# A change to a kernel

A Trainium2 kernel in Tile for eight cores. Each change is traced through the code before it is run; then its result is given, and at the end why.

## The inputs

From the reference program:

~~~python
D_MODEL = 1024
BATCH = 1
SEQ = 256
DEPTH = 1
DEC_BATCH = 1
DEC_SEQ = 2048
PAST_LEN = 512
GRID_W = 64
N_HEADS_GLA = 4
HEAD_DK = 128
HEAD_DV = 256
GLA_KDIM = N_HEADS_GLA * HEAD_DK
GLA_VDIM = N_HEADS_GLA * HEAD_DV
GATE_RANK = 16
GATE_NORM = 16.0
CHUNK = 64
N_FGROUPS = 4
FGROUP_CH = 128
FOURIER_DIM = N_FGROUPS * FGROUP_CH
ROPE_BASE = 10000.0
EPS = 1e-6
IN_DIM = 2 * GLA_KDIM + 2 * GLA_VDIM + 2 * GATE_RANK + 2 * FOURIER_DIM + 2 * D_MODEL
kernel_name = "hybrid_gla_fnet_diffusion_step"
_drawn_inputs = setup_float32
def setup_float32(seed: int = 0) -> dict:
    key = jax.random.key(0)
    ks = jax.random.split(key, 24)
    f32 = jnp.float32
    nrm = lambda k, shape, s: jax.random.normal(k, shape, f32) * s
    st_shape = (DEC_BATCH, DEPTH, N_HEADS_GLA, HEAD_DK, HEAD_DV)
    return {
        "x_prompt": nrm(ks[0], (BATCH, SEQ, D_MODEL), 1.0),
        "x_sample": nrm(ks[1], (DEC_BATCH, DEC_SEQ, D_MODEL), 1.0),
        "state_gla_fwd": nrm(ks[2], st_shape, 1.0),
        "state_gla_bwd": nrm(ks[3], st_shape, 1.0),
        "c": nrm(ks[4], (DEC_BATCH, D_MODEL), 1.0),
        "c_ctx": nrm(ks[5], (D_MODEL,), 1.0),
        "w_ada": nrm(ks[6], (DEPTH, D_MODEL, 3 * D_MODEL), 0.5 * D_MODEL ** -0.5),
        "b_ada": nrm(ks[7], (DEPTH, 3 * D_MODEL), 0.02),
        "norm_g": 1.0 + nrm(ks[8], (DEPTH, D_MODEL), 0.02),
        "w_in": nrm(ks[9], (DEPTH, D_MODEL, IN_DIM), D_MODEL ** -0.5),
        "w_alpha_fwd": nrm(ks[10], (DEPTH, GATE_RANK, GLA_KDIM), GATE_RANK ** -0.5),
        "b_alpha_fwd": nrm(ks[11], (DEPTH, GLA_KDIM), 0.02),
        "w_alpha_bwd": nrm(ks[12], (DEPTH, GATE_RANK, GLA_KDIM), GATE_RANK ** -0.5),
        "b_alpha_bwd": nrm(ks[13], (DEPTH, GLA_KDIM), 0.02),
        "gla_norm_g": 1.0 + nrm(ks[14], (DEPTH, HEAD_DV), 0.02),
        "w_four": nrm(ks[15], (DEPTH, N_FGROUPS, FGROUP_CH, FGROUP_CH), FGROUP_CH ** -0.5),
        "w_proj_a": nrm(ks[16], (DEPTH, GLA_VDIM, D_MODEL), GLA_VDIM ** -0.5),
        "w_proj_b": nrm(ks[17], (DEPTH, FOURIER_DIM, D_MODEL), FOURIER_DIM ** -0.5),
        "w_out": nrm(ks[18], (DEPTH, D_MODEL, D_MODEL), D_MODEL ** -0.5),
        "final_norm_g": 1.0 + nrm(ks[19], (D_MODEL,), 0.02),
    }
def setup_float32(seed=0):
    import zlib
    import numpy as np
    out = dict(_drawn_inputs(seed))
    spreads = {}
    factors = {'state_gla_fwd': 8.0,
     'state_gla_bwd': 8.0,
     'b_alpha_fwd': 5.591,
     'b_alpha_bwd': 5.597,
     'gla_norm_g': 8.0,
     'final_norm_g': 2.835}
    for name, (base, spread) in spreads.items():
        noise = np.random.default_rng([zlib.crc32(name.encode()), seed]).standard_normal(out[name].shape)
        drawn = base * np.exp(spread * noise) if base else spread * noise
        out[name] = __import__('jax').numpy.asarray(drawn.astype(out[name].dtype))
    for name, factor in factors.items():
        out[name] = (out[name] * factor).astype(out[name].dtype)
    return out
def setup_inputs():
    return {k: jnp.asarray(v).astype(jnp.bfloat16) for k, v in setup_float32(0).items()}
~~~

## The kernel

This version passes the check below. Parts that the changes do not touch are left out, as marked.

~~~python
import math
import ml_dtypes
import numpy as np
from concourse import bass, mybir
from concourse.libnrt import (
    PhysicalAddress,
    get_dma_mask_from_physical,
    logical_to_physical_core_id,
)
F32 = mybir.dt.float32
BF = mybir.dt.bfloat16
U16 = mybir.dt.uint16
ACT = mybir.ActivationFunctionType
ALU = mybir.AluOpType
POOL = mybir.EngineType.Pool
SP = mybir.EngineType.SP
PE = mybir.EngineType.PE
ACTE = mybir.EngineType.Activation
DVE = mybir.EngineType.DVE
EPS = 1e-6
D = 1024
NB = 9
NT = NB * 128
TT = 288
KC = 8
# ... lines 26 to 41 left out
def _bf(a):
    return np.ascontiguousarray(np.asarray(a, dtype=np.float64).astype(ml_dtypes.bfloat16))
# ... lines 44 to 60 left out
def _rope():
    n_freq = 32
    freqs = 10000.0 ** (-np.arange(n_freq) / n_freq)
    t = np.arange(2048)
    ang = np.stack([(t // 64)[:, None] * freqs, (t % 64)[:, None] * freqs], axis=1)
    c, s = np.cos(ang), np.sin(ang)
    cf = np.stack([c, c], axis=2).reshape(2048, 128)
    sf = np.stack([-s, s], axis=2).reshape(2048, 128)
    tab = np.stack([cf, sf], axis=1)
    return _bf(tab.reshape(2, 8, 128, 2, 128).transpose(0, 2, 1, 3, 4))
def _dft(n, half, cols):
    out = []
    for s in range(2):
        k = 2 * np.arange(cols) + s
        t = np.arange(half)
        ph = 2 * np.pi * ((t[:, None] * k[None, :]) % n) / n
        sc = 1.0 / math.sqrt(n * 128)
        out.append(np.stack([np.cos(ph) * sc, -np.sin(ph) * sc], axis=1))
    return np.stack(out)
def _peer(arm, rank):
    logical = arm.logical - arm.logical % 8 + rank
    phys = logical_to_physical_core_id(logical, arm.node_id_4, trn_type="TRN2")
    mask = get_dma_mask_from_physical(int(arm) % 128, phys)
    return PhysicalAddress.from_phys(phys, node_id=arm.node_id_4), mask
def _pair_masks(arm, me):
    out, used = {}, 0
    for dst in sorted(range(8), key=lambda r: (r // 4 == me // 4, r)):
        pa, m = _peer(arm, dst)
        e = [i for i in range(16) if (m & ~used) >> i & 1][:2]
        mk = sum(1 << i for i in e)
        used |= mk
        out[dst] = (pa, mk)
    return out
EVEN, ODD = [0, 2, 4, 6], [1, 3, 5, 7]
def kernel(tc, ins, outs):
# ... lines 96 to 118 left out
    with (
        tc.tile_pool(name="cst", bufs=1) as P,
        tc.tile_pool(name="big", bufs=5) as BIG,
        tc.tile_pool(name="rot", bufs=2) as R,
        tc.tile_pool(name="dr", bufs=1, space=bass.MemoryType.DRAM) as DR,
        tc.tile_pool(name="ps", bufs=7, space=bass.MemoryType.PSUM) as PS,
        tc.tile_pool(name="px", bufs=1, space=bass.MemoryType.PSUM) as PX,
    ):
        def ps(shape, dt=F32):
            return PS.tile(shape, dt, name="ps", tag="ps")
        def big(shape):
            return BIG.tile(shape, BF, name="big", tag="big")
        def ct(shape, dt, name, tag=None):
            return P.tile(shape, dt, name=name, tag=tag or name)
        def k1(shape, dt, name):
            return R.tile(shape, dt, name=name, tag="k1", bufs=8)
        def row(name):
            return R.tile([128, D], BF, name=name, tag="row", bufs=4)
# ... lines 137 to 139 left out
        xgp = ct([128, 4, KC, 32], BF, "xgp")
        up = ct([128, NT], BF, "up")
        rst = ct([128, 2, 256], BF, "rst")
        oA = [ct([128, 4, 2, 160], BF, "oA0"), ct([128, 4, 2, 128], BF, "oA1")]
        fA = ct([128, 4, 2, 128], BF, "fA")
        fAp = ct([128, 4, 2, 16], BF, "fAp")
        yw = [DR.tile([8, (64, 64, 64, 32, 32)[i], D], BF, name=f"yw{i}") for i in range(5)]
        yp = DR.tile([8, 32, D], BF, name="yp")
        yst = DR.tile([8, 128, 256], BF, name="yst")
        with tc.collective(
            replica_groups=[list(range(8))],
            shared_outs=[
                allr[:], xg0[:], xg1[:], xgp[:], up[:], rst[:], oA[0][:], oA[1][:], fA[:], fAp[:],
                *[y[:] for y in yw], yp[:], yst[:],
            ],
            sems=20,
        ) as cc, tc.manual_schedule(engines={PE, POOL, ACTE, DVE, SP}):
# ... lines 157 to 196 left out
            per = ct([128, 4], F32, "per")
            m0, m1, sgn = per[:, 0:1], per[:, 1:2], per[:, 2:3]
            rope = ct([128, 8, 2, 128], BF, "rope")
            wal = ct([33, 256], BF, "wal")
# ... lines 201 to 203 left out
            def after(inst, dep):
                tc.add_manual_dep(
                    inst.ins if hasattr(inst, "ins") else inst,
                    (dep.ins if hasattr(dep, "ins") else dep).name,
                    mybir.DependencyInfo(mybir.DependencyClass.Sync, mybir.DependencyReason.DATA),
                    reason="order",
                )
# ... lines 211 to 215 left out
            def rsqrt(o, i, scale, np_=128, bias=0.0):
                nc.scalar.activation(o, i, ACT.Ln, bias=epst[0:np_, :], scale=scale)
                nc.scalar.activation(o, o, ACT.Exp, bias=bias, scale=-0.5)
            def warm(n):
                pw_ = ps([128, 512])
                for _ in range(n):
                    nc.tensor.matmul(pw_[:], wz[:, 0:128], wz[:], start=True, stop=True)
            warm(6)
            silT = ct([128, 3, KC, 6], BF, "silT")
            nc.vector.memset(silT[:], 0.0)
# ... lines 226 to 229 left out
            def xsq(b, np_):
                if b == 1:
                    nc.vector.scalar_tensor_tensor(
                        xs_[b][:], xt[b][:], 1.0, xt[b][:], ALU.mult, ALU.mult, accum_out=ss[:, b : b + 1]
                    )
                else:
                    nc.scalar.activation(
                        xs_[b][0:np_, :], xt[b][0:np_, :], ACT.Square, accum_out=ss[0:np_, b : b + 1]
                    )
            def xscale(b, np_):
                nc.vector.tensor_scalar(xs_[b][0:np_, :], xt[b][0:np_, :], rs[0:np_, b : b + 1], None, ALU.mult)
            def xtr(b, np_):
                pt = ps([128, KC, 128], BF)
                for k in range(KC):
                    nc.tensor.transpose(
                        pt[:, k, 0:np_], xs_[b][0:np_, k * 128 : (k + 1) * 128], ident[0:np_, 0:np_]
                    )
                return pt
            def xevac(b, pt, np_):
                a_ = nc.scalar.copy(xh[b][:, 0:4, :], pt[:, 0:4, 0:np_])
                v_ = nc.vector.tensor_copy(xh[b][:, 4:8, :], pt[:, 4:8, 0:np_])
                return a_, v_
            pc_ = ps([128, 16], BF)
            nc.tensor.transpose(pc_[:], crow[0:16, :], ident[0:16, 0:16])
            warm(4)
            esl = ct([128, 16], F32, "esl")
            idf = ct([6, 6], F32, "idf")
# ... lines 257 to 262 left out
            )
            nc.vector.tensor_tensor(ss[:, 0:1], ss0[:, 0:1], ss0[:, 1:2], ALU.add)
            rsqrt(rs[:, 0:1], ss[:, 0:1], 1.0 / D)
            nc.scalar.activation(esl[:], pc_[:], ACT.Exp, scale=-1.0)
# ... lines 267 to 286 left out
            pt0 = xtr(0, 128)
            nc.vector.tensor_scalar(esl[:], esl[:], 1.0, None, ALU.add)
            nc.vector.reciprocal(esl[:], esl[:])
            xevac(0, pt0, 128)
            for j in range(3):
                nc.vector.tensor_tensor(
                    silT[:, j, :, 2 * j : 2 * j + 2], pc_[:].rearrange("p (c k) -> p k c", c=2),
                    esl[:].rearrange("p (c k) -> p k c", c=2), ALU.mult,
                )
            send_x(0, xg0, s_x0, s_xl)
            pr = ps([6, 128])
            for k in range(KC):
                for j in range(3):
                    nc.tensor.matmul(
                        pr[:], silT[:, j, k, :], w_ada[:, k, 128 * j : 128 * (j + 1)],
                        start=k == 0 and j == 0, stop=k == KC - 1 and j == 2,
                    )
            arow = ct([6, 128], F32, "arow")
            gr = nc.vector.tensor_tensor(arow[:], pr[:], b_ada[:], ALU.add)
            for arm in tc.SwitchCoreId([POOL], n=256):
                me = arm.logical % 8
                pm = _pair_masks(arm, me)
                cc.remote_dma_fused(
                    [
                        bass.RemoteDMATransfer(
                            dma_engine_mask=pm[d][1], srcs=[arow[:]],
                            dsts=[bass.Dst(allr[:, me, :], rid=pm[d][0].rid, pnc=pm[d][0].pnc, write_sem=s_ada.sem)],
                        )
                        for d in range(8)
                    ],
                    local_sem=s_adl,
                )
            cc.wait_inc(s_ada, 16, acquire=[allr[:]])
            xsq(1, 128)
            i_ = nc.sync.dma_start(out=w1[:, :, 0:256], in_=w_in[:, :, bass.ds(grp * 256 + 1024, 256)])
            after(i_, gr)
            nc.sync.dma_start(out=w1[:, :, 288:416], in_=w_in[:, :, bass.ds(grp * 128, 128)])
            w1_last = nc.sync.dma_start(out=w1[:, :, 416:544], in_=w_in[:, :, bass.ds(grp * 128 + 512, 128)])
            nc.sync.dma_start(out=rope[:], in_=rope_t[bass.ds(hs, 1)].rearrange("o p b c f -> p (o b) c f"))
            nc.sync.dma_start(out=wal[0:16, 0:128], in_=ins["w_alpha_fwd"][0])
            nc.sync.dma_start(out=wal[16:32, 128:256], in_=ins["w_alpha_bwd"][0])
            nc.sync.dma_start(out=wal[32:33, 0:128], in_=ins["b_alpha_fwd"][:, :])
            nc.sync.dma_start(out=wal[32:33, 128:256], in_=ins["b_alpha_bwd"][:, :])
            warm(5)
            p = ps([128, 16], BF)
            nc.tensor.transpose(p[:], crow[32:48, :], ident[32:48, 32:48])
            nrm = ct([128, 16], F32, "nrm")
            nc.vector.tensor_copy(nrm[:], p[:])
            rsqrt(rs[:, 1:2], ss[:, 1:2], 1.0 / D)
            xscale(1, 128)
            pt1 = xtr(1, 128)
            pa_ = ps([128, 18, 2])
            for r in range(6):
                nc.tensor.matmul(
                    pa_[:, 3 * r : 3 * r + 3, :].rearrange("p j c -> p (j c)"), allr[:, r, :],
                    idf[:], start=True, stop=True,
                )
            sh = ct([128, KC, 2], F32, "sh")
            sca = ct([128, KC, 2], F32, "sca")
            nc.vector.scalar_tensor_tensor(
                sca[:], pa_[:, 8:16, :], 1.0,
                nrm[:, 0:8].rearrange("p (k o) -> p k o", o=1).broadcast_to([128, KC, 2]),
                ALU.add, ALU.mult,
            )
            nc.vector.tensor_copy(sh[:], pa_[:, 0:8, :])
            xsq(2, 32)
            rsqrt(rs[0:32, 2:3], ss[0:32, 2:3], 1.0 / D, 32)
            xscale(2, 32)
            ptp = xtr(2, 32)
            hT = ct([128, KC, NT], BF, "hT")
            hTt = ct([128, KC, TT], BF, "hTt")
            def aff(eng, o, i, k, cnd):
                return eng.tensor_scalar(
                    o, i, sca[:, k, cnd : cnd + 1], sh[:, k, cnd : cnd + 1], ALU.mult, ALU.add
                )
            cc.wait_inc(s_x0, 16, acquire=[xg0[:]])
            for k in range(KC):
                o_ = hT[:, k, 0:1024].rearrange("p (r i t) -> p r i t", r=4, i=2)[:, :, 0, :]
                if k in (2, 4, 7):
                    nc.scalar.activation(
                        o_, xg0[:, :, k, :], ACT.Identity, bias=sh[:, k, 0:1], scale=sca[:, k, 0:1]
                    )
                else:
                    aff(nc.vector, o_, xg0[:, :, k, :], k, 0)
            for i_ in xevac(1, pt1, 128):
                after(i_, w1_last)
            xevac(2, ptp, 32)
            send_x(1, xg1, s_x1)
            send_x(2, xgp, s_xp)
            cc.wait_inc(
                s_adl, 16, acquire_for_writing=[arow[:]],
                block_collective=True,
            )
            cc.wait_inc(s_xl, 16, acquire_for_writing=[xh[0][:]], block_collective=True)
            v_ = ct([128, NB, 256], BF, "v")
            sga = ct([128, NB, 256], BF, "sga")
            sT = ct([128, NB, 128], BF, "sT")
            qg = ct([128, 2, NB, 256], BF, "qg", "xg0")
            qk = qg[:, 0]
            gt = qg[:, 1].rearrange("p b (d f) -> p b d f", d=2)
            rT = ct([33, NB, 128], BF, "rT")
            uo = ct([128, NT], BF, "uo")
            rn = [ct([128, 33], BF, f"rn{i}") for i in range(NB)]
            for t in rn:
                nc.vector.memset(t[:, 32:33], 1.0)
            rn_of = {}
            def bl(t, b0, n, st):
                return t[:, b0 : b0 + (n - 1) * st + 1 : st]
            def main(b):
                pA = ps([128, 288])
                pB = ps([128, 256])
                for k in range(KC):
                    lhs = hT[:, k, b * 128 : (b + 1) * 128]
                    nc.tensor.matmul(pA[:], lhs, w1[:, k, 0:288], start=k == 0, stop=k == KC - 1)
                    nc.tensor.matmul(pB[:], lhs, w1[:, k, 288:544], start=k == 0, stop=k == KC - 1)
                rn_of[b] = rn[b]
                nc.vector.tensor_copy(rn_of[b][:, 0:32], pA[:, 256:288])
                if b < 8:
                    t1 = k1([128, 2, 128], BF, "rt1")
                    t2 = k1([128, 2, 128], BF, "rt2")
                    q2 = pB[:, 0:256].rearrange("p (a f) -> p a f", a=2)
                    nc.vector.tensor_tensor(
                        t1[:], q2, rope[:, b, 0:1, :].broadcast_to([128, 2, 128]), ALU.mult
                    )
                    qv = pB[:, 0:256].rearrange("p (h j f) -> p h j f", j=2, f=32)
                    tv = t2[:].rearrange("p a (h j f) -> p (a h) j f", j=2, f=32)
                    sv = rope[:, b, 1, :].rearrange("p (h j f) -> p h j f", j=2, f=32)
                    for j in range(2):
                        nc.vector.tensor_tensor(
                            tv[:, :, j, :].rearrange("p (a h) f -> p a h f", a=2),
                            qv[:, :, 1 - j, :].rearrange("p (a h) f -> p a h f", a=2),
                            sv[:, :, j, :].rearrange("p (a h) f -> p a h f", a=1).broadcast_to([128, 2, 2, 32]),
                            ALU.mult,
                        )
                    nc.vector.tensor_tensor(
                        qk[:, b, :], t1[:].rearrange("p a f -> p (a f)"),
                        t2[:].rearrange("p a f -> p (a f)"), ALU.add,
                    )
                else:
                    nc.vector.tensor_copy(qk[:, b, :], pB[:, 0:256])
                nc.scalar.copy(v_[:, b, :], pA[:, 0:256])
            def gaunit(bs):
                pg = ps([128, 2, 256])
                for i, b in enumerate(bs):
                    for k in range(KC):
                        nc.tensor.matmul(
                            pg[:, i, :], hT[:, k, b * 128 : (b + 1) * 128], wga[:, k, :],
                            start=k == 0, stop=k == KC - 1,
                        )
                nc.scalar.activation(sga[:, bs[0] : bs[-1] + 1, :], pg[:, 0 : len(bs), :], ACT.Silu)
            def rtr(b):
                pr_ = ps([33, 128], BF)
                nc.tensor.transpose(pr_[:], rn_of[b][:], ident)
                nc.scalar.copy(rT[:, b, :], pr_[:])
            def gates(bs):
                n = len(bs)
                st = bs[1] - bs[0] if n > 1 else 1
                pg = ps([128, 2, 256])
                for i, b in enumerate(bs):
                    nc.tensor.matmul(pg[:, i, :], rT[:, b, :], wal[:], start=True, stop=True)
                ab = R.tile([128, 2, 256], F32, name="gab")
                nc.scalar.activation(ab[:, 0:n, :], pg[:, 0:n, :], ACT.Abs)
                nc.scalar.activation(ab[:, 0:n, :], ab[:, 0:n, :], ACT.Exp, scale=-1.0)
                nc.scalar.activation(ab[:, 0:n, :], ab[:, 0:n, :], ACT.Ln, bias=1.0)
                nc.vector.scalar_tensor_tensor(
                    bl(gt, bs[0], n, st).rearrange("p b d f -> p b (d f)"),
                    pg[:, 0:n, :], 0.0, ab[:, 0:n, :], ALU.min, ALU.subtract,
                )
            def umat(bs):
                n = len(bs)
                st = bs[1] - bs[0] if n > 1 else 1
                pu = ps([128, 4, 128])
                for k in range(KC):
                    mv = bl(hT[:, k, :].rearrange("p (b t) -> p b t", b=NB), bs[0], n, st)
                    nc.tensor.matmul(pu[:, 0:n, :], wu[:, k, :], mv, start=k == 0, stop=k == KC - 1)
                nc.scalar.copy(bl(uo[:].rearrange("p (b t) -> p b t", b=NB), bs[0], n, st), pu[:, 0:n, :])
            qd = [ct([128, NB, 128], BF, f"qd{i}") for i in range(2)]
            ki = [ct([128, NB, 128], BF, f"ki{i}") for i in range(2)]
            ke = [ct([128, NB, 128], BF, f"ke{i}") for i in range(2)]
            px_ = PX.tile([128, 37], F32, name="px")
            px = px_[:, 0:36].rearrange("p (d b e) -> p d b e", d=2, e=2)
            pE_ = px_[:, 36:37]
            def decays(bs):
                n = len(bs)
                st = bs[1] - bs[0] if n > 1 else 1
                b0 = bs[0]
                pq = ps([128, 4, 2, 128], BF)
                for i, b in enumerate(bs):
                    nc.tensor.transpose(pq[:, i, 0, :], qk[:, b, 0:128], ident)
                    nc.tensor.transpose(pq[:, i, 1, :], qk[:, b, 128:256], ident)
                for d in range(2):
                    pc = ps([128, 4, 128])
                    for i, b in enumerate(bs):
                        g = gt[:, b, d, :]
                        pos = b if d == 0 or b == 8 else 7 - b
                        nc.tensor.matmul(pc[:, i, :], g, (M_f, M_b)[d], start=True, stop=True)
                        nc.tensor.matmul(px[:, d, pos, :], g, (X_f, X_b)[d], start=True, stop=True)
                    eq = k1([128, 4, 128], BF, "eq")
                    ek = k1([128, 4, 128], BF, "ek")
                    nc.scalar.activation(eq[:, 0:n, :], pc[:, 0:n, :], ACT.Exp, scale=1.0 / 16)
                    nc.scalar.activation(ek[:, 0:n, :], pc[:, 0:n, :], ACT.Exp, scale=-1.0 / 16)
                    nc.vector.tensor_tensor(bl(qd[d], b0, n, st), pq[:, 0:n, 0, :], eq[:, 0:n, :], ALU.mult)
                    nc.vector.tensor_tensor(bl(ki[d], b0, n, st), pq[:, 0:n, 1, :], ek[:, 0:n, :], ALU.mult)
                    pe = ps([128, 4, 128])
                    nc.tensor.matmul(pe[:, 0:n, :], (L_suf, L_pre)[d], bl(gt[:, :, d, :], b0, n, st), start=True, stop=True)
                    ee = k1([128, 4, 128], BF, "ee")
                    nc.scalar.activation(ee[:, 0:n, :], pe[:, 0:n, :], ACT.Exp, scale=1.0 / 16)
                    nc.vector.tensor_tensor(
                        bl(ke[d], b0, n, st), bl(qk[:, :, 128:256], b0, n, st), ee[:, 0:n, :], ALU.mult
                    )
            csw = ct([128, 256], BF, "csw")
            ua = ct([128, 3 * NT], BF, "ua", "xg1")
            um = ua[:, 0:NT]
            AB = ua[:, NT : 3 * NT].rearrange("p (b c f) -> p b c f", b=NB, c=2)
            fS = ct([128, 1026], BF, "fS")
            fTp = ct([128, 8, 16], BF, "fTp")
            def abmat(b0, n):
                pab = ps([128, 2, 256])
                for i in range(n):
                    nc.tensor.matmul(
                        pab[:, i, :], um[:, (b0 + i) * 128 : (b0 + i + 1) * 128], csw[:], start=True, stop=True
                    )
                cp = nc.scalar.copy if n == 1 else nc.vector.tensor_copy
                cp(AB[:, b0 : b0 + n, :, :].rearrange("p b c f -> p b (c f)"), pab[:, 0:n, :])
            def send_f(src, dst, sem):
                for arm in tc.SwitchCoreId([POOL], n=256):
                    me = arm.logical % 8
                    pm = _pair_masks(arm, me)
                    cc.remote_dma_fused(
                        [
                            bass.RemoteDMATransfer(
                                dma_engine_mask=pm[d][1], srcs=[src(d, me)],
                                dsts=[
                                    bass.Dst(
                                        dst[:, me % 4, me // 4, :], rid=pm[d][0].rid, pnc=pm[d][0].pnc,
                                        write_sem=sem.sem,
                                    )
                                ],
                            )
                            for d in range(8)
                        ]
                    )
# ... lines 529 to 532 left out
            gx = ct([128, 1], BF, "gx")
            gate_x = nc.gpsimd.tensor_copy(gx[:], xg1[:, 0, 0, 0:1])
            for k in range(KC):
                aff(
# ... lines 537 to 539 left out
            def bulk(out, in_, gate=None):
                i_ = nc.sync.dma_start(out=out, in_=in_)
                if gate is not None:
                    after(i_, gate)
            s0 = ct([128, 2, 256], BF, "s0")
            bulk(cst[:, 128:1157], consts[:, 128:1157], gate_x)
            bulk(wfour[:], ins["w_four"][0, 0])
            bulk(per[:], per_t[bass.ds(hs, 1)].rearrange("o p f -> (o p) f"))
            bulk(s0[:, 0, :], ins["state_gla_fwd"][0, 0, 0])
            bulk(s0[:, 1, :], ins["state_gla_bwd"][0, 0, 0])
            dftp = ct([128, 2, 128], BF, "dftp")
            bulk(dftp[:], dftp_t[bass.ds(hs, 1)].rearrange("o p c k -> (o p) c k"))
            selt = ct([6, 6, 128], BF, "selt")
            bulk(selt[:], sel_t[:, :, :])
            fold = ct([128, 2, 128], F32, "fold")
            bulk(fold[:], fold_t[:, :, :])
            bulk(wga[:], w_in[:, :, bass.ds(grp * 256 + 2048, 256)])
            dftu = []
            for u in range(2):
                t = big([128, 4, 2, 512])
                bulk(t[:], dft_t[bass.ds(hs, 1), u].rearrange("o p t c k -> (o p) t c k"))
                dftu.append(t)
            main(4)
            rtr(0)
            rtr(2)
            cc.wait_inc(s_xp, 16, acquire=[xgp[:]])
            for k in range(KC):
                aff(
                    nc.vector, hT[:, k, 1024:1152].rearrange("p (r t) -> p r t", r=4), xgp[:, :, k, :], k, 1
                )
            for k in range(KC):
                aff(nc.gpsimd, hTt[:, k, 0:128], xh[0][:, k, :], k, 0)
                aff(nc.gpsimd, hTt[:, k, 128:160], xh[2][:, k, :], k, 1)
                aff(nc.gpsimd, hTt[:, k, 160:288], xh[1][:, k, :], k, 0)
            main(6)
            umat(ODD)
            umat([8])
            for arm in tc.SwitchCoreId([POOL], n=256):
                pa, m = _peer(arm, (arm.logical % 8) ^ 4)
                cc.remote_dma(
                    up[:], uo[:], remote_sem=s_u, pid=pa.pnc, routing_id=pa.rid, dma_engine_mask=m
                )
            gates([0, 2])
            main(1)
            rtr(4)
            rtr(6)
            main(3)
            gates([4, 6])
            pw = ps([128, 256])
            nc.tensor.matmul(pw[:, 0:128], Ccos, wfour[:], start=True, stop=True)
            nc.tensor.matmul(pw[:, 128:256], Csin, wfour[:], start=True, stop=True)
            nc.vector.tensor_copy(csw[:], pw[:])
            main(5)
            rtr(1)
            decays(EVEN)
            rtr(3)
            cc.wait_inc(s_u, 8, acquire=[up[:]])
            um_inst = nc.vector.scalar_tensor_tensor(um, uo[:], sgn, up[:], ALU.mult, ALU.add)
            wmg = []
            gate = um_inst
            for u in range(4):
                t = big([128, KC, 512])
                bulk(t[:], w_in[:, :, 4128 + 512 * u : 4128 + 512 * (u + 1)], gate)
                gate = None
                wmg.append(t)
            xw = [ct([128, 2, 512], BF, "xw0", "xt0"), ct([128, 512], BF, "xw1")]
            xm = ct([128, 1024], BF, "xm", "xt2")
            xr = ct([128, 2, 256], BF, "xr", "xt1")
            xq, fgq, fgw = xm[:, 0:256], xm[:, 256:512], xm[:, 512:1024]
            for c in range(4):
                cs_ = slice(256 * c, 256 * (c + 1))
                bulk(xq[32 * c : 32 * c + 32, :], ins["x_prompt"][0][:, cs_])
                bulk(
                    fgq[32 * c : 32 * c + 32, :],
                    ins["final_norm_g"][cs_].rearrange("(o d) -> o d", o=1).broadcast_to([32, 256]),
                )
                bulk(
                    xr[32 * c : 32 * c + 32, :, :],
                    ins["x_sample"][0, 192:256, cs_].rearrange("(w t) f -> t w f", w=2),
                )
            for c in range(2):
                cs_ = slice(512 * c, 512 * (c + 1))
                bulk(
                    xw[0][64 * c : 64 * c + 64, :, :],
                    ins["x_sample"][0, 0:128, cs_].rearrange("(w t) f -> t w f", w=2),
                )
                bulk(xw[1][64 * c : 64 * c + 64, :], ins["x_sample"][0, 128:192, cs_])
                bulk(
                    fgw[64 * c : 64 * c + 64, :],
                    ins["final_norm_g"][cs_].rearrange("(o d) -> o d", o=1).broadcast_to([64, 512]),
                )
            wgb = big([128, KC, 512])
            bulk(wgb[:], w_in[:, :, 3616:4128])
            wpb = big([128, 4, D])
            bulk(wpb[:], ins["w_proj_b"][0].rearrange("(k p) n -> p k n", p=128))
            wpa, wo = [], []
            for lst, nm in ((wpa, "w_proj_a"), (wo, "w_out")):
                for u in range(2):
                    t = big([128, KC, 512])
                    bulk(t[:], ins[nm][0].rearrange("(k p) n -> p k n", p=128)[:, :, 512 * u : 512 * (u + 1)])
                    lst.append(t)
            main(7)
            rtr(5)
            main(8)
            rtr(7)
            gates([1, 3])
            abmat(8, 1)
            abmat(0, 2)
            rtr(8)
            abmat(2, 2)
            abmat(4, 2)
            abmat(6, 2)
            gates([5, 7])
            gates([8])
            pfp = ps([128, 128])
            for cs in range(2):
                nc.tensor.matmul(pfp[:], AB[:, 8, cs, :], dftp[:, cs, :], start=cs == 0, stop=cs == 1)
            nc.scalar.copy(fTp[:], pfp[:].rearrange("p (d f) -> p d f", d=8))
            send_f(lambda d, me: fTp[:, d, :], fAp, s_fp)
            pP, pQ = ps([128, 512]), ps([128, 512])
            def dftblk(tb):
                mv = dftu[tb // 4][:, tb % 4]
                nc.tensor.matmul(pP[:], AB[:, tb, 0, :], mv[:, 0, :], start=tb == 0, stop=tb == 7)
                nc.tensor.matmul(pQ[:], AB[:, tb, 1, :], mv[:, 1, :], start=tb == 0, stop=tb == 7)
            for tb in range(4):
                dftblk(tb)
            decays(ODD)
            for tb in range(4, 8):
                dftblk(tb)
            decays([8])
            for tb in range(8):
                nc.tensor.matmul(pE_, AB[:, tb, 0, :], alt, start=tb == 0, stop=tb == 7)
            Qs = R.tile([128, 512], F32, name="Qs", tag="gab")
            nc.scalar.copy(Qs[:], pQ[:])
            nc.vector.tensor_copy(fS[:, 512:513], pE_)
            nc.vector.tensor_tensor(fS[:, 1024:512:-1], pP[:], Qs[:], ALU.subtract)
            nc.vector.tensor_tensor(fS[:, 0:512], pP[:], Qs[:], ALU.add)
            send_f(lambda d, me: fS[:, 128 * d + (me // 4 if d >= 4 else 0) :][:, 0:128], fA, s_f)
            ex = ct([128, 2, NB, 2], F32, "ex")
            nc.scalar.activation(ex[:], px[:], ACT.Exp, scale=1.0 / 16)
            Lm = ct([128, NB, 2, 256], BF, "Lm", "xg1")
            Sb = ct([128, NB, 2, 256], BF, "Sb", "xg0")
            post = ct([128, 8 * NT], BF, "post", "hT")
            oT = [
                post[:, 0:1280].rearrange("p (d h t) -> p d h t", d=4, h=2),
                post[:, 1280 : 2 * NT].rearrange("p (d h t) -> p d h t", d=4, h=2),
            ]
            mT = post[:, 2 * NT : 4 * NT].rearrange("p (k t) -> p k t", k=KC)
            gbs = post[:, 4 * NT : 5 * NT].rearrange("p (g t) -> p g t", g=4)
            fg = post[:, 5 * NT : 6 * NT].rearrange("p (g t) -> p g t", g=4)
            a2s = post[:, 6 * NT : 8 * NT].rearrange("p (k t) -> p k t", k=KC)
            run = [None, None]
            pds = {}
            stt_out = ct([128, 4, 256], BF, "stt_out")
            pdS = ct([128, 2, 256], F32, "pdS")
            def dstates(d, pair):
                pd = ps([128, 2, 256])
                for i, n in enumerate(pair):
                    nc.tensor.matmul(pd[:, i, :], ke[d][:, n, :], v_[:, n, :], start=True, stop=True)
                    pds[d, n] = pd[:, i, :]
            def chain(d, n):
                pos = n if d == 0 else 7 - n
                if run[d] is None:
                    new = k1([128, 256], F32, f"run{d}")
                    nc.vector.tensor_copy(new[:], pds[d, n])
                else:
                    nc.scalar.activation(Lm[:, n, d, :], run[d][:], ACT.Copy, scale=ex[:, d, pos, 0:1])
                    new = k1([128, 256], F32, f"run{d}")
                    nc.vector.scalar_tensor_tensor(
                        new[:], run[d][:], ex[:, d, pos, 1:2], pds[d, n], ALU.mult, ALU.add
                    )
                run[d] = new
                if pos == 7:
                    nc.vector.tensor_copy(stt_out[:, 2 * d, :], new[:])
            def scores(bs):
                n = len(bs)
                b0 = bs[0]
                pS = ps([128, 2, 2, 128])
                for i, b in enumerate(bs):
                    for d in range(2):
                        nc.tensor.matmul(pS[:, i, d, :], ki[d][:, b, :], qd[d][:, b, :], start=True, stop=True)
                o = sT[:, b0 : b0 + n, :]
                nc.vector.tensor_tensor(
                    o, pS[:, 0:n, 1, :],
                    mask_b2.rearrange("p (o f) -> p o f", o=1).broadcast_to([128, n, 128]), ALU.mult,
                )
                nc.vector.copy_predicated(
                    o, mask_f.bitcast(U16).rearrange("p (o f) -> p o f", o=1).broadcast_to([128, n, 128]),
                    pS[:, 0:n, 0, :],
                )
            th = ct([128, 16, TT], BF, "th", "w1")
            def mgunit(obs, lo, n):
                pm = ps([128, len(obs), n])
                for i, ob in enumerate(obs):
                    for k in range(KC):
                        nc.tensor.matmul(
                            pm[:, i, :], wmg[ob // 4][:, k, (ob % 4) * 128 : (ob % 4 + 1) * 128],
                            hTt[:, k, lo : lo + n], start=k == 0, stop=k == KC - 1,
                        )
                nc.scalar.activation(th[:, obs[0] : obs[-1] + 1, lo : lo + n], pm[:], ACT.Tanh, scale=0.5)
            def gbunit(obs, lo, n):
                pm = ps([128, len(obs), n])
                for i, ob in enumerate(obs):
                    for k in range(KC):
                        nc.tensor.matmul(
                            pm[:, i, :], wgb[:, k, ob * 128 : (ob + 1) * 128], hTt[:, k, lo : lo + n],
                            start=k == 0, stop=k == KC - 1,
                        )
                nc.scalar.activation(gbs[:, obs[0] : obs[-1] + 1, lo : lo + n], pm[:], ACT.Silu)
            def grp(n_obs, m):
                return [list(range(i, min(i + m, n_obs))) for i in range(0, n_obs, m)]
            for q in range(4):
                f, bk = (2 * q, 2 * q + 1), (7 - 2 * q, 6 - 2 * q)
                dstates(0, f)
                dstates(1, bk)
                for i in range(2):
                    chain(0, f[i])
                    chain(1, bk[i])
                if q == 0:
                    pd = ps([128, 2, 256])
                    for d in range(2):
                        nc.tensor.matmul(pd[:, d, :], ke[d][:, 8, :], v_[:, 8, :], start=True, stop=True)
                    nc.scalar.copy(pdS[:], pd[:])
                    nc.vector.tensor_copy(stt_out[:, 1, :], pdS[:, 0, :])
                    nc.vector.tensor_copy(stt_out[:, 3, :], pdS[:, 1, :])
                    scores([8])
                scores([2 * q, 2 * q + 1])
                gaunit([2 * q, 2 * q + 1])
            for arm in tc.SwitchCoreId([POOL], n=256):
                me = arm.logical % 8
                pa, m = _peer(arm, me ^ 4)
                lo = 0 if me < 4 else 2
                cc.remote_dma(
                    rst[:], stt_out[:, lo : lo + 2, :], remote_sem=s_st,
                    pid=pa.pnc, routing_id=pa.rid, dma_engine_mask=m,
                )
            cc.wait_inc(s_st, 8, acquire=[rst[:]])
            gaunit([8])
            for o in range(12):
                mgunit([o], 0, TT)
            cdt = ct([128, 2, 9], F32, "cdt")
            cdm = ct([128, 2, 8], F32, "cdm")
            nc.vector.memset(cdt[:, :, 0:1], 1.0)
            for i in range(7):
                nc.vector.tensor_tensor(cdt[:, :, i + 1], cdt[:, :, i], ex[:, :, i, 1], ALU.mult)
            nc.vector.tensor_tensor(cdm[:], cdt[:, :, 0:8], ex[:, :, 0:8, 0], ALU.mult)
            s0m = ct([128, 2, 256], BF, "s0m")
            nc.vector.tensor_scalar(s0m[:, 0, :], s0[:, 0, :], m0, None, ALU.mult)
            nc.vector.tensor_scalar(s0m[:, 1, :], s0[:, 1, :], m1, None, ALU.mult)
            Ini = ct([128, 2, 256], BF, "Ini")
            Inp = ct([128, 2, 256], BF, "Inp")
            fst = ct([128, 2, 256], BF, "fst")
            for d in range(2):
                mk = (m1, m0)[d]
                nc.vector.scalar_tensor_tensor(Ini[:, d, :], rst[:, 0, :], mk, s0m[:, d, :], ALU.mult, ALU.add)
                nc.vector.tensor_scalar(Inp[:, d, :], rst[:, 1, :], mk, None, ALU.mult)
                nc.vector.tensor_scalar(Sb[:, 8, d, :], Inp[:, d, :], ex[:, d, 8, 0:1], None, ALU.mult)
            for n in range(8):
                for d in range(2):
                    pos = n if d == 0 else 7 - n
                    if pos == 0:
                        nc.vector.tensor_scalar(Sb[:, n, d, :], Ini[:, d, :], ex[:, d, 0, 0:1], None, ALU.mult)
                    else:
                        nc.vector.scalar_tensor_tensor(
                            Sb[:, n, d, :], Ini[:, d, :], cdm[:, d, pos : pos + 1], Lm[:, n, d, :], ALU.mult, ALU.add
                        )
            for d in range(2):
                nc.vector.scalar_tensor_tensor(
                    fst[:, d, :], Inp[:, d, :], ex[:, d, 8, 1:2], pdS[:, d, :], ALU.mult, ALU.add
                )
            ssq = ct([128, NB], F32, "ssq")
            ro = ct([128, NB], F32, "ro")
            ogs = {}
            jk = ct([128, 256], BF, "jk")
            ogt = [ct([128, n, 256], BF, f"og{i}", f"xh{i}") for i, n in enumerate((4, 4, 1))]
            def outp(bs):
                n = len(bs)
# ... lines 817 to 875 left out
            def fmul(c0, n, src):
                nc.vector.tensor_tensor(
                    fg[:, :, c0 : c0 + n].rearrange("p g (m s) -> p g s m", s=2), src,
                    gbs[:, :, c0 : c0 + n].rearrange("p g (m s) -> p g s m", s=2), ALU.mult,
                )
            def projb(obs, lo, n):
                pt = ps([128, len(obs), n])
                for i, ob in enumerate(obs):
                    for g in range(4):
                        nc.tensor.matmul(
                            pt[:, i, :], wpb[:, g, ob * 128 : (ob + 1) * 128], fg[:, g, lo : lo + n],
                            start=g == 0, stop=g == 3,
                        )
                a2 = a2s[:, obs[0] : obs[-1] + 1, lo : lo + n]
                nc.vector.scalar_tensor_tensor(
                    a2, th[:, 8 + obs[0] : 8 + obs[-1] + 1, lo : lo + n], 1.0, pt[:], ALU.add, ALU.mult
                )
                return a2
            def proja(obs, lo, n, a2):
                pt = ps([128, len(obs), n])
                for i, ob in enumerate(obs):
                    c0 = (ob % 4) * 128
                    for k in range(KC):
                        nc.tensor.matmul(
                            pt[:, i, :], wpa[ob // 4][:, k, c0 : c0 + 128], oA[0 if lo == 0 else 1][:, k // 2, k % 2, :],
                            start=k == 0, stop=k == KC - 1,
                        )
                a1 = k1([128, len(obs) * n], BF, "a1")
                a1 = a1[:].rearrange("p (o t) -> p o t", t=n)
                nc.vector.scalar_tensor_tensor(
                    a1, th[:, obs[0] : obs[-1] + 1, lo : lo + n], 1.0, pt[:], ALU.add, ALU.mult
                )
                nc.vector.tensor_tensor(mT[:, obs[0] : obs[-1] + 1, lo : lo + n], a1, a2, ALU.add)
            s2 = ct([128, 6], F32, "s2")
            r2 = ct([128, 6], F32, "r2")
            srcs = []
            def store(full, n, dst, sem, out):
                t = 128 // n
                parts = [full[t * c : t * c + t, :] for c in range(n)]
                srcs.extend(parts)
                f = D // n
                for arm in tc.SwitchCoreId([POOL], n=256):
                    me = arm.logical % 8
                    if me:
                        pa, m = _peer(arm, 0)
                        eng = [i for i in range(16) if m >> i & 1]
                        cc.remote_dma_fused(
                            [
                                bass.RemoteDMATransfer(
                                    dma_engine_mask=sum(1 << i for i in eng[c::n]), srcs=[parts[c]],
                                    dsts=[
                                        bass.Dst(
                                            dst[me, :, f * c : f * (c + 1)], rid=pa.rid, pnc=pa.pnc,
                                            write_sem=sem.sem,
                                        )
                                    ],
                                )
                                for c in range(n)
                            ],
                            local_sem=s_yl,
                        )
                    else:
                        cc.wait_inc(sem, 3 * 16 + 4 * 8, acquire=[dst])
                for arm in tc.SwitchCoreId([SP], n=256):
                    if arm.logical % 8 == 0:
                        nc.sync.dma_start(
                            out=out[0].rearrange("t (c f) -> c t f", c=n), in_=full
                        )
                        nc.sync.dma_start(out=out[1:8], in_=dst[1:8])
            ysv = outs[1][0].rearrange("(r t) d -> r t d", r=8)
            def wavec(i, ng, lo, gbv, xv, fgv, dstage, sem, out, mid=None):
                m, n = 128 // ng, D // ng
                pz = ps([128, n])
                for k in range(KC):
                    for c in range(ng):
                        f0 = n * c
                        nc.tensor.matmul(
                            pz[m * c : m * c + m, :], mT[:, k, lo : lo + m],
                            wo[f0 // 512][:, k, f0 % 512 : f0 % 512 + n],
                            start=k == 0, stop=k == KC - 1,
                        )
                    if k == 6 and mid is not None:
                        mid()
                yq = k1([128, n], BF, "yq")
                jq = k1([128, n], BF, "jq")
                nc.vector.tensor_tensor(yq[:], pz[:], gbv, ALU.mult)
                nc.vector.tensor_tensor(yq[:], yq[:], xv, ALU.add)
                nc.scalar.activation(jq[:], yq[:], ACT.Square, accum_out=s2[:, i : i + 1])
                return yq, jq, i, ng, fgv, dstage, sem, out
            def wavef(yq, jq, i, ng, fgv, dstage, sem, out):
                m, n = 128 // ng, D // ng
                pf_ = ps([128, 1])
                nc.tensor.matmul(pf_[:], fold[:, 0 if ng == 4 else 1, :], s2[:, i : i + 1], start=True, stop=True)
                rsqrt(r2[:, i : i + 1], pf_[:], 1.0 / D)
                nc.vector.scalar_tensor_tensor(jq[:], yq[:], r2[:, i : i + 1], fgv, ALU.mult, ALU.mult)
                store(jq[:], ng, dstage[:], sem, out)
            def wave64(w, mid=None):
                lo = (0, 64, 160)[w]
                t0 = 64 * w
                xv = xw[0][:, w, :] if w < 2 else xw[1][:]
                return wavec(w, 2, lo, gbw, xv, fgw, yw[w], (s_y0, s_y1, s_y2)[w], ysv[:, t0 : t0 + 64, :], mid)
            def wave32(w, mid=None):
                t0 = 192 + 32 * w
                return wavec(
                    4 + w, 4, t0 + 32, gbr, xr[:, w, :], fgq, yw[3 + w], (s_y4, s_y5)[w], ysv[:, t0 : t0 + 32, :], mid
                )
            def wave_p(mid=None):
                return wavec(3, 4, 128, gbq, xq, fgq, yp, s_y3, outs[0][0].rearrange("(r t) d -> r t d", r=8), mid)
            GA = [[0, 1, 2], [3, 4, 5], [6, 7]]
            GB = [[0, 1, 2, 3], [4, 5, 6, 7]]
            def gate_rows():
                pgw = ps([128, 512])
                for c in range(2):
                    for i in range(4):
                        ch = 16 + 4 * c + i
                        nc.tensor.matmul(
                            pgw[64 * c : 64 * c + 64, 128 * i : 128 * (i + 1)], selt[:, 2 * (ch % 3), 0:64],
                            gbf[:, ch // 3 - 5, :], start=True, stop=True,
                        )
                nc.scalar.mul(gbw, pgw[:], 0.5)
                pgq = ps([128, 2, 256])
                for cnd in range(2):
                    for c in range(4):
                        for i in range(2):
                            ch = 16 + 2 * c + i
                            nc.tensor.matmul(
                                pgq[32 * c : 32 * c + 32, cnd, 128 * i : 128 * (i + 1)],
                                selt[:, 2 * (ch % 3) + cnd, 0:32],
                                gbf[:, ch // 3 - 5, :], start=True, stop=True,
                            )
                nc.scalar.mul(gbr, pgq[:, 0, :], 0.5)
                nc.scalar.mul(gbq, pgq[:, 1, :], 0.5)
            NLE, SILU = "natural_log_exp_and_others", "silu_and_others"
            nc.scalar.preload_act_table_set(NLE)
            outp([8])
            outp([0, 2])
            outp([4, 6])
            outp([1, 3])
            outp([5, 7])
            nc.scalar.preload_act_table_set(SILU)
            mgunit([12], 0, TT)
            mgunit([13], 0, TT)
            otr([8])
            otr([0, 2])
            otr([4, 6])
            send_o(0, s_oa)
            for arm in tc.SwitchCoreId([POOL], n=256):
                me = arm.logical % 8
                pa, m = _peer(arm, 0)
                cc.remote_dma(
                    yst[me], fst[:, 1, :] if me < 4 else fst[:, 0, :],
                    remote_sem=s_ys, pid=pa.pnc, routing_id=pa.rid, dma_engine_mask=m,
                )
                if me == 0:
                    cc.wait_inc(s_ys, 4 * 16 + 4 * 8, acquire=[yst[:]])
            for arm in tc.SwitchCoreId([SP], n=256):
                if arm.logical % 8 == 0:
                    nc.sync.dma_start(out=outs[2][0, 0].rearrange("h k v -> h k v"), in_=yst[4:8])
                    nc.sync.dma_start(out=outs[3][0, 0].rearrange("h k v -> h k v"), in_=yst[0:4])
            mgunit([14], 0, TT)
            mgunit([15], 0, TT)
            for o in range(4):
                gbunit([o], 0, TT)
            otr([1, 3])
            otr([5, 7])
            send_o(1, s_ob)
            gate_rows()
            fmul(0, 128, fA[:, :, :, 0:64])
            fmul(128, 32, fAp[:])
            fmul(160, 128, fA[:, :, :, 64:128])
            nc.scalar.preload_act_table_set(NLE)
            for o in GA:
                a2 = projb(o, 0, 160)
                proja(o, 0, 160, a2)
            w_0 = wave64(0)
            w_1 = wave64(1, lambda: wavef(*w_0))
            w_c = wave_p(lambda: wavef(*w_1))
            b2b = [projb(GB[0], 160, 128)]
            b2b.append(projb(GB[1], 160, 128))
            for o, a2 in zip(GB, b2b):
                proja(o, 160, 128, a2)
                if o[0] == 0:
                    wavef(*w_c)
            w_2 = wave64(2)
            w_3 = wave32(0)
            w_4 = wave32(1, lambda: wavef(*w_2))
            wavef(*w_3)
            wavef(*w_4)
            for arm in tc.SwitchCoreId([POOL], n=256):
                me = arm.logical % 8
                if me:
                    _, m = _peer(arm, 0)
                    cc.wait_inc(s_yl, 6 * bin(m).count("1"), acquire_for_writing=srcs, block_collective=True)
~~~

## The check

Each version is built for the chip and then run in the instruction-level simulator with its race detector on. The run must end, and the outputs must be finite and agree with the reference within bounds. A version can fail by a data race, a semaphore race, a deadlock, NaN or inf, wrong values, a read of memory that it has not written, or a refusal by the build. The simulator fills memory that was never written with NaN and refuses most reads of bytes that still belong to an earlier tile. Tile gives a tile its slot at its first write; tiles of one tag take their slots in the order in which the code first writes them, while other ready work may be reordered; a deadlock over slots is found when the kernel is built.

## Change 1, to the kernel above

~~~diff
--- before.py
+++ after.py
@@ -335,6 +335,7 @@
             rsqrt(rs[:, 1:2], ss[:, 1:2], 1.0 / D)
             xscale(1, 128)
             pt1 = xtr(1, 128)
+            warm(4)
             pa_ = ps([128, 18, 2])
             for r in range(6):
                 nc.tensor.matmul(
@@ -594,7 +595,7 @@
             decays(EVEN)
             rtr(3)
             cc.wait_inc(s_u, 8, acquire=[up[:]])
-            um_inst = nc.vector.scalar_tensor_tensor(um, uo[:], sgn, up[:], ALU.mult, ALU.add)
+            um_inst = nc.gpsimd.scalar_tensor_tensor(um, uo[:], sgn, up[:], ALU.mult, ALU.add)
             wmg = []
             gate = um_inst
             for u in range(4):
@@ -638,33 +639,36 @@
                     t = big([128, KC, 512])
                     bulk(t[:], ins[nm][0].rearrange("(k p) n -> p k n", p=128)[:, :, 512 * u : 512 * (u + 1)])
                     lst.append(t)
+            pP, pQ = ps([128, 512]), ps([128, 512])
+            def dftblk(tb):
+                mv = dftu[tb // 4][:, tb % 4]
+                nc.tensor.matmul(pP[:], AB[:, tb, 0, :], mv[:, 0, :], start=tb == 0, stop=tb == 7)
+                nc.tensor.matmul(pQ[:], AB[:, tb, 1, :], mv[:, 1, :], start=tb == 0, stop=tb == 7)
             main(7)
             rtr(5)
+            abmat(0, 2)
+            abmat(2, 2)
             main(8)
             rtr(7)
+            abmat(4, 2)
+            abmat(6, 2)
             gates([1, 3])
             abmat(8, 1)
-            abmat(0, 2)
+            dftblk(0)
             rtr(8)
-            abmat(2, 2)
-            abmat(4, 2)
-            abmat(6, 2)
+            dftblk(1)
+            dftblk(2)
             gates([5, 7])
+            dftblk(3)
             gates([8])
+            dftblk(4)
             pfp = ps([128, 128])
             for cs in range(2):
                 nc.tensor.matmul(pfp[:], AB[:, 8, cs, :], dftp[:, cs, :], start=cs == 0, stop=cs == 1)
             nc.scalar.copy(fTp[:], pfp[:].rearrange("p (d f) -> p d f", d=8))
             send_f(lambda d, me: fTp[:, d, :], fAp, s_fp)
-            pP, pQ = ps([128, 512]), ps([128, 512])
-            def dftblk(tb):
-                mv = dftu[tb // 4][:, tb % 4]
-                nc.tensor.matmul(pP[:], AB[:, tb, 0, :], mv[:, 0, :], start=tb == 0, stop=tb == 7)
-                nc.tensor.matmul(pQ[:], AB[:, tb, 1, :], mv[:, 1, :], start=tb == 0, stop=tb == 7)
-            for tb in range(4):
-                dftblk(tb)
             decays(ODD)
-            for tb in range(4, 8):
+            for tb in range(5, 8):
                 dftblk(tb)
             decays([8])
             for tb in range(8):
@@ -750,6 +754,7 @@
                 return [list(range(i, min(i + m, n_obs))) for i in range(0, n_obs, m)]
             for q in range(4):
                 f, bk = (2 * q, 2 * q + 1), (7 - 2 * q, 6 - 2 * q)
+                gaunit([2 * q, 2 * q + 1])
                 dstates(0, f)
                 dstates(1, bk)
                 for i in range(2):
@@ -764,7 +769,6 @@
                     nc.vector.tensor_copy(stt_out[:, 3, :], pdS[:, 1, :])
                     scores([8])
                 scores([2 * q, 2 * q + 1])
-                gaunit([2 * q, 2 * q + 1])
             for arm in tc.SwitchCoreId([POOL], n=256):
                 me = arm.logical % 8
                 pa, m = _peer(arm, me ^ 4)
@@ -954,7 +958,7 @@
                             wo[f0 // 512][:, k, f0 % 512 : f0 % 512 + n],
                             start=k == 0, stop=k == KC - 1,
                         )
-                    if k == 6 and mid is not None:
+                    if k == KC - 1 and mid is not None:
                         mid()
                 yq = k1([128, n], BF, "yq")
                 jq = k1([128, n], BF, "jq")
@@ -1049,8 +1053,9 @@
                 proja(o, 0, 160, a2)
             w_0 = wave64(0)
             w_1 = wave64(1, lambda: wavef(*w_0))
-            w_c = wave_p(lambda: wavef(*w_1))
+            w_c = wave_p()
             b2b = [projb(GB[0], 160, 128)]
+            wavef(*w_1)
             b2b.append(projb(GB[1], 160, 128))
             for o, a2 in zip(GB, b2b):
                 proja(o, 160, 128, a2)
~~~

### Trace

1. The hunks, in order.
 - H1: `warm(4)` after `xtr(1, 128)`. One more `ps` tile `pw_`, four matmuls from `wz`.
 - H2: `um_inst` moves from DVE to Pool. It touches `um` (tile `ua`, tag `xg1`), `uo`, `sgn`, `up`, and the gate of the first `wmg` load.
 - H3: `pP, pQ` and `dftblk` are defined earlier. `abmat(0..6, 2)` moves before `gates([1, 3])`. `dftblk(0)` to `dftblk(4)` are spread among `rtr(8)`, the gates and `pfp`; 5 to 7 stay between the two decays.
 - H4: `gaunit([2q, 2q+1])` moves to the head of each `q` trip (`hT`, `wga`, `sga`, one `ps`).
 - H5: `mid()` runs at k == 7 instead of k == 6.
 - H6: `wavef(*w_1)` leaves `wave_p` and runs after `projb(GB[0])`. It touches tag `k1`, `ps`, and store order.

2. H1. Does `wz` hold data, and is a slot free? `warm(5)` a few lines earlier reads the same `wz[:, 0:128]` and `wz[:]`. `pw_` is written only by PE with `start=True, stop=True`, and nothing reads it. Live `ps` tiles: `pc_` ended with the three `silT` products, `pr` with `arow`, the transposed `p` with `nrm`. `pt1` is live until `xevac(1, pt1, 128)`. Adding `pw_`, `pa_` and `ptp` makes four of seven. None of the earlier releases needs a later PE instruction. Lines 267 to 286 are left out, but they precede an unchanged run of `ps` tiles. `pt1` sits in its own tile, hence its own bank, so the `start` of the warm matmuls cannot disturb it. Closed.

3. H2, operands: `nc.gpsimd.scalar_tensor_tensor(um, uo[:], sgn, up[:], ALU.mult, ALU.add)`. All are SBUF: `uo` and `up` are BF [128, 1152], `um` is `ua[:, 0:NT]`, `sgn` is `per[:, 2:3]` in F32. No PSUM operand reaches Pool, which the Trainium skill's GPSIMD page forbids. The kernel already runs `aff(nc.gpsimd, ...)`, a two-operation tensor_scalar with pointer scalars, and that page describes two-tensor operations on Pool. It does not state whether the builder takes the scalar_tensor_tensor form on Pool; this remains a modest risk. The value is the same multiply and add, with a bf16 result.

4. H2, order. Is `up` complete at the read? `cc.wait_inc(s_u, 8, acquire=[up[:]])` precedes it and names `up`, so the access is ordered after the wait. `uo` is written by `nc.scalar.copy` in `umat`, and `per` by `bulk(per[:], ...)`; Tile tracks both as cross-engine producers. Does the same-engine hazard between Q7 cores apply? Core k handles partitions 16k to 16k+15, and no Pool instruction before it produces `um`'s inputs: they come from ACT, DMA and the peer. No stale read arises.

5. H2, slot of `xg1`. The first write of `ua` is now on Pool and has to wait for all readers of `xg1`: `gate_x` on Pool and the `aff` operations, which are earlier in program order. DVE and ACT then write `AB` in another part of the same slot. Could an `AB` copy land before those readers end? Each copy reads `pab`, whose matmul reads `um`, which comes from the Pool instruction, itself after the release. The chain holds.

6. H2, cycle through SP. The first `wmg` load waits for `um_inst` through `after(i_, gate)`. Pool needs `per`, issued on SP before that load. It also needs the peer's `uo`, sent earlier in every core's Pool program and dependent on `umat`, whose inputs were loaded before. The `hTt` operations on Pool precede the remote DMA as before. Pool never waits for a later SP load here, so no cycle.

7. H3, producers. PE order is now main(7), rtr(5), abmat(0,2), abmat(2,2), main(8), rtr(7), abmat(4,2), abmat(6,2), gates([1,3]), abmat(8,1), dftblk(0). `abmat(0, 2)` reads `um[:, 0:256]` and `csw`; `csw` is copied from `pw` after main(3). First trip: `dftblk(0)` reads `AB[:, 0]`, from abmat(0,2). `dftblk(3)` reads `AB[:, 3]`, from abmat(2,2). `dftblk(4)` reads `dftu[1][:, 0]` and `AB[:, 4]`, from abmat(4,2). The last, `dftblk(7)`, reads `AB[:, 7]`, from abmat(6,2). `pfp` reads `AB[:, 8]`, from abmat(8,1). Blocks 0..4, then 5..7 make eight, with `start` at 0 and `stop` at 7, each exactly once.

8. H3, gates against `rtr`. `gates([1, 3])` needs rT 1 and 3, both earlier. `gates([5, 7])` follows rtr(5) and rtr(7), and `gates([8])` follows rtr(8). `decays(ODD)` needs gates 1, 3, 5, 7, and `decays([8])` needs gates 8. All hold.

9. H3, PSUM. `pP` and `pQ` take slots at `dftblk(0)`, leaving five. rtr and gates use one each, `pfp` one. Does `decays(ODD)` fit? It takes `pq`, then `pc` and `pe` for each direction: at most 1 + 4 = 5, so 7 in all even with no early release, and these were already its neighbours before. The open groups of `pP` and `pQ` have whole banks: another tile's `first_mm` clears only its own bank, by the Trainium skill's PSUM page. `pE_` shares the `px` bank, yet its loop still begins after `decays([8])`, the last `px` matmul. No bits are lost.

10. H3, `big` with five slots. `dftu` 0, 1 and `wmg` 0, 1, 2 fill them. `wmg[3]` waits for a release, which `dftblk(3)` gives for `dftu[0]`, now earlier. `wgb` waits for `dftblk(7)`. Does PE need any load queued behind `wmg[3]` before `dftblk(3)`? `wga`, `dftp`, `wfour` and `s0` are queued before the `wmg` loads, and `xw` and later are used much later. No deadlock follows.

11. H4. At q = 0 `gaunit([0, 1])` reads `hT` and `wga`. `post` shares tag `hT`, so has it been written yet? Its printed writers are `gbunit`, `projb`, `fmul` and `proja`, all later, and `gaunit([8])` still reads `hT` after the loop. q = 1 gives blocks 2, 3 and q = 3 gives 6, 7: `sga` coverage is unchanged. Slots: `pg`, two `pd`, at q = 0 one more `pd` and the `pS` tiles; at most six together with no release. Old `pP` and `pQ` are freed by `Qs` and the `fS` operations, earlier on ACT and DVE. Silu on ACT waits only for PE.

12. H5. At k == 7 `mid()` comes after the last `pz` matmul and before `yq` is allocated. `pf_` is another tile. Its inputs `fold` and `s2[:, i]` come from the previous wave's ACT work. Nothing in `mid` depends on the new `yq`.

13. H6, `k1` with eight slots. `jq` tiles may stay held until `s_yl` at the end, so a count is needed. After w_0 and w_1: jq0, yq1, jq1. wave_p adds yqc and jqc: 5. `wavef(*w_1)` drops yq1: 4. The first a1 makes 5 and goes, then `wavef(*w_c)` drops yqc: 3; the second a1 peaks at 4. w_2 gives 5, w_3 gives 7, `mid` in w_4 drops yq2: 6, w_4 gives 8. It fits exactly, and the final peak does not involve the moved call.

14. H6, semaphores and order. Stores remain w_0, w_1, w_c, w_2, w_3, w_4 on every core, each with its own `sem`. The `s_yl` total is still six stores. Rank 0's Pool waits for `s_y1` at the same place in the sequence, and the peers' Pool queues never wait on rank 0 there. `b2b` results live in `a2s`, columns 160 to 287, apart from the `mT` columns that the open waves read.

15. Weighing. No printed dependency breaks; slot counts peak at 7 of 7 and 8 of 8. The riskiest new access is the Pool write of `um` over the old `xg1` bytes with a read of `up`; it is closed by `cc.wait_inc(s_u, 8, acquire=[up[:]])` and the slot release. The remaining doubt is a build refusal of that operation on Pool. The forecast is a pass.

Verdict before the run: it passes the check (chance of passing: 84 in 100).

### Result

The version was refused by the build.

~~~text
ValueError: I-2010: Engine Pool is invalid for TensorScalarPtr instruction. Must be DVE. A scalar_tensor_tensor runs only on the Vector engine (DVE), and the compiler refuses the program. Use nc.vector.scalar_tensor_tensor
~~~

## Trying a fix

The message refuses engine Pool for a TensorScalarPtr instruction built from scalar_tensor_tensor, a form only DVE may run. The only such call on Pool is the changed line `um_inst = nc.gpsimd.scalar_tensor_tensor(um, uo[:], sgn, up[:], ALU.mult, ALU.add)`; every other printed scalar_tensor_tensor is on `nc.vector`. Step 3 of the trace left this as a modest risk. The repair must form uo * sgn + up in operations that Pool takes. `aff` already runs tensor_scalar with pointer scalars on Pool, and the Trainium skill's GPSIMD Engine Reference describes a tensor_tensor add there. A multiply into `um` and an in-place add keep the work on Pool. `um_inst` must name the add, since the first `wmg` load is gated on it. Returning the line to DVE would also build, but would drop the move.

~~~diff
--- before.py
+++ after.py
@@ -596,5 +596,6 @@
             rtr(3)
             cc.wait_inc(s_u, 8, acquire=[up[:]])
-            um_inst = nc.gpsimd.scalar_tensor_tensor(um, uo[:], sgn, up[:], ALU.mult, ALU.add)
+            nc.gpsimd.tensor_scalar(um, uo[:], sgn, None, ALU.mult)
+            um_inst = nc.gpsimd.tensor_tensor(um, um, up[:], ALU.add)
             wmg = []
             gate = um_inst
~~~

No scalar_tensor_tensor remains on Pool, so this refusal goes. Both operations cover the same 128 partitions, so each Q7 core reads back only its own product, and `abmat` still waits for the add. The product is now rounded to bf16, which is exact if `sgn` is plus or minus 1, as its name makes likely. No tile or slot is added: ps stays at most 7 and k1 at 8. What remains is a fault elsewhere in the change that the build refusal hid. Chance of passing: 87 in 100.

The patched version passed the check.

The run confirms that the build takes both Pool operations and that the outputs stay within bounds; the patched version was not run on a chip. The patch cures the fault for the check. It gives up the single fused instruction and puts one bf16 rounding between product and sum. That `sgn` is plus or minus 1 was a guess at left-out lines, which the run does not settle. The other hunks passed together with it; none of them was run alone.

## Why change 1 failed

The rule that decides the case is the builder's own, and the message states it: a call of this form is bound to one engine, whatever its operands, dtypes and memories are. Before the change the `nc.vector` prefix on this line kept to that rule; the operands and the wait on `s_u` did not change.

On a chip. The build refuses this version, so no program exists and nothing reaches a chip.

The trace in hindsight. Step 3 went wrong. It checked memory and dtypes, then took `aff(nc.gpsimd, ...)` as support. That call is `eng.tensor_scalar`, with one tensor input, and the two-tensor Pool operation that the page cited in step 3 describes is a plain `tensor_tensor`. Neither covers the fused form. The step noted this gap as "a modest risk", and step 15 still forecast a pass. The printed code gives a hint, not proof: every printed `scalar_tensor_tensor` of the passing kernel is on `nc.vector`, while the printed Pool compute is `tensor_copy` and `tensor_scalar`.

Step 14 also errs in saying that rank 0's Pool waits for `s_y1`. The `cc.wait_inc(sem, 3 * 16 + 4 * 8, acquire=[dst])` in `store` has no `block_collective=True`, so it holds no engine. It makes rank 0's later accesses of `dst`, here the SP load from `dst[1:8]`, wait for the count. The order of stores is unchanged either way.

Step 12 is wrong about one input: `s2[:, i]` comes from the previous wave's ACT work, but `fold` is loaded by `bulk(fold[:], fold_t[:, :, :])` long before. Its conclusion stands. The patched version passed with the hunks behind steps 7, 9, 10 and 13 unchanged.

To carry over. When a change moves a compute call to Pool, check that the builder accepts that exact operation there. A `tensor_scalar` or `tensor_tensor` on Pool does not show that `scalar_tensor_tensor` is allowed, since the message restricts it to DVE.
